# Moving the second norm's gain multiply from GpSimd to VectorE, and reordering ScalarE's writes of the normalised rows before the expert phase

A Trainium2 kernel in raw Bass, reviewed for correctness before it was run.

## The reference

~~~python
import jax, jax.numpy as jnp
from jax import lax
import numpy as np
D_MODEL = 1024
BATCH = 1
SEQ = 256
DEPTH = 1
DEC_BATCH = 8
DEC_SEQ = 1
PAST_LEN = 2048
PAGE_SIZE = 128
N_META = 16
CONV_WIDTH = 31
D_CONV = D_MODEL
N_RET_HEADS = 4
RET_DK = D_MODEL // N_RET_HEADS
RET_DV = 2 * RET_DK
D_QK = N_RET_HEADS * RET_DK
D_V = N_RET_HEADS * RET_DV
CHUNK = 128
ROPE_BASE = 10000.0
N_GROUPS = 4
EXPERTS_PER_GROUP = 4
N_EXPERTS = N_GROUPS * EXPERTS_PER_GROUP
TOP_K_INNER = 2
D_EXPERT = D_MODEL // 2
EPS = 1e-6
D_IN = 2 * D_CONV + 2 * D_QK + 2 * D_V + 2 * D_MODEL
kernel_name = 'hybrid_conv_retention_hmoe_step'
def _rmsnorm(x, g):
    xf = x.astype(jnp.float32)
    y = xf * lax.rsqrt(jnp.mean(xf * xf, -1, keepdims=True) + EPS)
    return (y * g.astype(jnp.float32)).astype(x.dtype)
def _rotary(x, pos):
    half = x.shape[-1] // 2
    freqs = jnp.power(ROPE_BASE, -jnp.arange(half, dtype=jnp.float32) / half)
    ang = pos.astype(jnp.float32)[:, None] * freqs[None, :]
    cos = jnp.cos(ang)[None, :, None, :]
    sin = jnp.sin(ang)[None, :, None, :]
    xf = x.astype(jnp.float32)
    x1, x2 = xf[..., :half], xf[..., half:]
    return jnp.concatenate([x1 * cos - x2 * sin, x1 * sin + x2 * cos], -1)
def _ret_log_gamma():
    return jnp.log(1.0 - jnp.exp2(-5.0 - jnp.arange(N_RET_HEADS, dtype=jnp.float32)))
def _retention_chunk(q, k, v, S, lg):
    L = q.shape[1]
    idx = jnp.arange(L, dtype=jnp.float32)
    diff = idx[:, None] - idx[None, :]
    dmat = jnp.where((diff >= 0)[None], jnp.exp(jnp.maximum(diff, 0.0)[None] * lg[:, None, None]), 0.0)
    scores = jnp.einsum('bihd,bjhd->bhij', q, k) * dmat[None]
    o = jnp.einsum('bhij,bjhe->bihe', scores, v)
    q_dec = q * jnp.exp((idx[:, None] + 1.0) * lg[None, :])[None, :, :, None]
    o = o + jnp.einsum('bihd,bhde->bihe', q_dec, S)
    k_dec = k * jnp.exp((L - 1.0 - idx)[:, None] * lg[None, :])[None, :, :, None]
    S_new = jnp.exp(L * lg)[None, :, None, None] * S + jnp.einsum('bjhd,bjhe->bhde', k_dec, v)
    return o, S_new
def _retention(q, k, v, S0, n_lead):
    lg = _ret_log_gamma()
    outs = []
    S = S0
    if n_lead > 0:
        o, S = _retention_chunk(q[:, :n_lead], k[:, :n_lead], v[:, :n_lead], S, lg)
        outs.append(o)
        q, k, v = q[:, n_lead:], k[:, n_lead:], v[:, n_lead:]
    B, T = q.shape[0], q.shape[1]
    n_full = T // CHUNK
    if n_full > 0:
        Tf = n_full * CHUNK
        def to_chunks(a):
            return jnp.swapaxes(a[:, :Tf].reshape(B, n_full, CHUNK, *a.shape[2:]), 0, 1)
        def step(S, qkv):
            o, S = _retention_chunk(qkv[0], qkv[1], qkv[2], S, lg)
            return S, o
        S, o = lax.scan(step, S, (to_chunks(q), to_chunks(k), to_chunks(v)))
        outs.append(jnp.swapaxes(o, 0, 1).reshape(B, Tf, N_RET_HEADS, RET_DV))
        q, k, v = q[:, Tf:], k[:, Tf:], v[:, Tf:]
    if q.shape[1] > 0:
        o, S = _retention_chunk(q, k, v, S, lg)
        outs.append(o)
    return jnp.concatenate(outs, 1), S
def _mixer(h, S0, buf0, pos, n_lead, w_in, b_gates, conv_w, conv_b, conv_ln_g, conv_ln_b,
           w_conv_out, ret_gn_g, w_ret_out, w_o):
    B, T, _ = h.shape
    proj = h @ w_in
    sizes = [D_CONV, D_CONV, D_QK, D_QK, D_V, D_V, D_MODEL, D_MODEL]
    offs, acc = [], 0
    for s in sizes[:-1]:
        acc += s
        offs.append(acc)
    glu_a, glu_b, q, k, v, g_ret, gate_a, gate_b = jnp.split(proj, offs, axis=-1)
    u = glu_a * jax.nn.sigmoid(glu_b)
    ext = jnp.concatenate([buf0.astype(u.dtype), u], axis=1)
    buf_new = ext[:, ext.shape[1] - (CONV_WIDTH - 1):]
    c = lax.conv_general_dilated(ext, conv_w[:, None, :].astype(ext.dtype), window_strides=(1,),
                                 padding='VALID', dimension_numbers=('NWC', 'WIO', 'NWC'),
                                 feature_group_count=D_CONV) + conv_b
    cf = c.astype(jnp.float32)
    mu = jnp.mean(cf, -1, keepdims=True)
    var = jnp.mean(jnp.square(cf - mu), -1, keepdims=True)
    cn = (cf - mu) * lax.rsqrt(var + EPS) * conv_ln_g.astype(jnp.float32) + conv_ln_b.astype(jnp.float32)
    y_a = jax.nn.silu(cn).astype(h.dtype) @ w_conv_out
    qh = _rotary(q.reshape(B, T, N_RET_HEADS, RET_DK), pos)
    kh = _rotary(k.reshape(B, T, N_RET_HEADS, RET_DK), pos) * (RET_DK ** -0.5)
    vh = v.reshape(B, T, N_RET_HEADS, RET_DV).astype(jnp.float32)
    o, S_new = _retention(qh, kh, vh, S0.astype(jnp.float32), n_lead)
    omu = jnp.mean(o, -1, keepdims=True)
    ovar = jnp.mean(jnp.square(o - omu), -1, keepdims=True)
    on = ((o - omu) * lax.rsqrt(ovar + EPS)).reshape(B, T, D_V) * ret_gn_g.astype(jnp.float32)
    y_b = (on * jax.nn.silu(g_ret.astype(jnp.float32))).astype(h.dtype) @ w_ret_out
    g_a = jax.nn.sigmoid(gate_a + b_gates[:D_MODEL])
    g_b = jax.nn.sigmoid(gate_b + b_gates[D_MODEL:])
    out = (g_a * y_a + g_b * y_b) @ w_o
    return out.astype(h.dtype), S_new.astype(S0.dtype), buf_new.astype(buf0.dtype)
def _hier_moe(h, w_coarse, b_coarse, w_fine, b_fine, w_gate_e, w_up_e, w_down_e):
    B, T, D = h.shape
    t = h.reshape(B * T, D)
    cprob = jax.nn.softmax((t @ w_coarse + b_coarse).astype(jnp.float32), axis=-1)
    g_sel = jnp.argmax(cprob, axis=-1)
    p_g = jnp.take_along_axis(cprob, g_sel[:, None], axis=1)[:, 0]
    fl = (t @ w_fine + b_fine).astype(jnp.float32).reshape(B * T, N_GROUPS, EXPERTS_PER_GROUP)
    sel = jnp.take_along_axis(fl, g_sel[:, None, None], axis=1)[:, 0]
    vals, idx = lax.top_k(sel, TOP_K_INNER)
    w = jax.nn.softmax(vals, axis=-1)
    eid = g_sel[:, None] * EXPERTS_PER_GROUP + idx
    comb = p_g[:, None] * jnp.sum(w[..., None] * jax.nn.one_hot(eid, N_EXPERTS, dtype=jnp.float32), axis=1)
    hg = jnp.einsum('nd,edf->nef', t, w_gate_e)
    hu = jnp.einsum('nd,edf->nef', t, w_up_e)
    act = jax.nn.silu(hg) * hu * comb[:, :, None].astype(hg.dtype)
    out = jnp.einsum('nef,efd->nd', act, w_down_e)
    return out.reshape(B, T, D).astype(h.dtype)
def _layer(x, S0, buf0, pos, n_lead, norm_mix_g, w_in, b_gates, conv_w, conv_b, conv_ln_g, conv_ln_b,
           w_conv_out, ret_gn_g, w_ret_out, w_o, norm_ffn_g, w_coarse, b_coarse, w_fine, b_fine,
           w_gate_e, w_up_e, w_down_e):
    h = _rmsnorm(x, norm_mix_g)
    mix, S_new, buf_new = _mixer(h, S0, buf0, pos, n_lead, w_in, b_gates, conv_w, conv_b, conv_ln_g,
                                 conv_ln_b, w_conv_out, ret_gn_g, w_ret_out, w_o)
    x = x + mix
    x = x + _hier_moe(_rmsnorm(x, norm_ffn_g), w_coarse, b_coarse, w_fine, b_fine, w_gate_e, w_up_e, w_down_e)
    return x, S_new, buf_new
def setup_inputs(seed: int = 0) -> dict:
    key = jax.random.key(seed)
    ks = jax.random.split(key, 32)
    def nrm(k, shape, scale):
        return jax.random.normal(k, shape, jnp.float32) * scale
    L = DEPTH
    return {
        'x_prompt': nrm(ks[0], (BATCH, SEQ, D_MODEL), 1.0),
        'x_sample': nrm(ks[1], (DEC_BATCH, DEC_SEQ, D_MODEL), 1.0),
        'state_ret': nrm(ks[2], (L, DEC_BATCH, N_RET_HEADS, RET_DK, RET_DV), 0.5),
        'state_conv': nrm(ks[3], (L, DEC_BATCH, CONV_WIDTH - 1, D_CONV), 0.5),
        'meta_tokens': nrm(ks[4], (N_META, D_MODEL), 1.0),
        'norm_mix_g': 1.0 + nrm(ks[5], (L, D_MODEL), 0.02),
        'w_in': nrm(ks[6], (L, D_MODEL, D_IN), D_MODEL ** -0.5),
        'b_gates': nrm(ks[7], (L, 2 * D_MODEL), 0.02),
        'conv_w': nrm(ks[8], (L, CONV_WIDTH, D_CONV), CONV_WIDTH ** -0.5),
        'conv_b': nrm(ks[9], (L, D_CONV), 0.02),
        'conv_ln_g': 1.0 + nrm(ks[10], (L, D_CONV), 0.02),
        'conv_ln_b': nrm(ks[11], (L, D_CONV), 0.02),
        'w_conv_out': nrm(ks[12], (L, D_CONV, D_MODEL), D_CONV ** -0.5),
        'ret_gn_g': 1.0 + nrm(ks[13], (L, D_V), 0.02),
        'w_ret_out': nrm(ks[14], (L, D_V, D_MODEL), D_V ** -0.5),
        'w_o': nrm(ks[15], (L, D_MODEL, D_MODEL), D_MODEL ** -0.5),
        'norm_ffn_g': 1.0 + nrm(ks[16], (L, D_MODEL), 0.02),
        'w_coarse': nrm(ks[17], (L, D_MODEL, N_GROUPS), D_MODEL ** -0.5),
        'b_coarse': nrm(ks[18], (L, N_GROUPS), 0.01),
        'w_fine': nrm(ks[19], (L, D_MODEL, N_EXPERTS), D_MODEL ** -0.5),
        'b_fine': nrm(ks[20], (L, N_EXPERTS), 0.01),
        'w_gate_e': nrm(ks[21], (L, N_EXPERTS, D_MODEL, D_EXPERT), D_MODEL ** -0.5),
        'w_up_e': nrm(ks[22], (L, N_EXPERTS, D_MODEL, D_EXPERT), D_MODEL ** -0.5),
        'w_down_e': nrm(ks[23], (L, N_EXPERTS, D_EXPERT, D_MODEL), D_EXPERT ** -0.5),
        'norm_final_g': 1.0 + nrm(ks[24], (D_MODEL,), 0.02),
    }
def reference(x_prompt, x_sample, state_ret, state_conv, meta_tokens, norm_mix_g, w_in, b_gates, conv_w,
              conv_b, conv_ln_g, conv_ln_b, w_conv_out, ret_gn_g, w_ret_out, w_o, norm_ffn_g, w_coarse,
              b_coarse, w_fine, b_fine, w_gate_e, w_up_e, w_down_e, norm_final_g):
    Bp = x_prompt.shape[0]
    meta = jnp.broadcast_to(meta_tokens[None].astype(x_prompt.dtype), (Bp, N_META, D_MODEL))
    yp = jnp.concatenate([meta, x_prompt], axis=1)
    pos_p = jnp.arange(yp.shape[1], dtype=jnp.float32)
    pos_s = PAST_LEN + jnp.arange(x_sample.shape[1], dtype=jnp.float32)
    ys = x_sample
    zero_S = jnp.zeros((Bp, N_RET_HEADS, RET_DK, RET_DV), state_ret.dtype)
    zero_buf = jnp.zeros((Bp, CONV_WIDTH - 1, D_CONV), state_conv.dtype)
    sp, bp, ss, bs = [], [], [], []
    for l in range(DEPTH):
        lp = (norm_mix_g[l], w_in[l], b_gates[l], conv_w[l], conv_b[l], conv_ln_g[l], conv_ln_b[l],
              w_conv_out[l], ret_gn_g[l], w_ret_out[l], w_o[l], norm_ffn_g[l], w_coarse[l], b_coarse[l],
              w_fine[l], b_fine[l], w_gate_e[l], w_up_e[l], w_down_e[l])
        yp, s1, b1 = _layer(yp, zero_S, zero_buf, pos_p, N_META, *lp)
        ys, s2, b2 = _layer(ys, state_ret[l], state_conv[l], pos_s, 0, *lp)
        sp.append(s1)
        bp.append(b1)
        ss.append(s2)
        bs.append(b2)
    y_prompt = _rmsnorm(yp, norm_final_g)[:, N_META:]
    y_sample = _rmsnorm(ys, norm_final_g)
    new_state_ret_prompt = jnp.stack(sp, 0)
    new_state_conv_prompt = jnp.stack(bp, 0)
    new_state_ret_sample = jnp.stack(ss, 0)
    new_state_conv_sample = jnp.stack(bs, 0)
    return (y_prompt, y_sample, new_state_ret_prompt, new_state_conv_prompt, new_state_ret_sample, new_state_conv_sample)
_drawn_inputs = setup_inputs
def setup_inputs(seed=0):
    import zlib
    import numpy as np
    out = dict(_drawn_inputs(seed))
    spreads = {}
    factors = {'b_gates': 8.0,
     'conv_ln_g': 19.187,
     'conv_ln_b': 18.75,
     'ret_gn_g': 21.54,
     'b_coarse': 22.365,
     'b_fine': 31.529,
     'norm_final_g': 7.822,
     'norm_ffn_g': 5.113}
    for name, (base, spread) in spreads.items():
        noise = np.random.default_rng([zlib.crc32(name.encode()), seed]).standard_normal(out[name].shape)
        drawn = base * np.exp(spread * noise) if base else spread * noise
        out[name] = __import__('jax').numpy.asarray(drawn.astype(out[name].dtype))
    for name, factor in factors.items():
        out[name] = (out[name] * factor).astype(out[name].dtype)
    return out
~~~

## The kernel before

This version passed the check below.

Parts that the change does not touch are left out, as marked.

~~~python
import concourse.bass as bass
from concourse import mybir
from contextlib import ExitStack
import numpy as np
D = 1024
KT = D // 128
SEQ, NMETA, NSAMP = 256, 16, 8
TP = NMETA + SEQ
T = TP + NSAMP
TOKENS = [(0, 128), (128, 128), (256, T - 256)]
ARRIVAL = (0, 2, 1)
NH, DK, DV = 4, 256, 512
ET = NH * DV // 128
CW = 31
PAD = CW - 1
UW = PAD + T
NE, NG, DE = 16, 4, 512
PAST = 2048
EPS = 1e-6
GAMMA = [1.0 - 2.0 ** (-5 - h) for h in range(NH)]
CAP = 128
N = T - NMETA
MT = [(0, 128), (128, 128), (256, N - 256)]
OUT = slice(NMETA, T)
ROUNDS = -(-N // CAP)
BANKS = 7
WS = 3
RS = 5
ES = 4
LOOK = 3
ABSENT = 2048
LAST = (NE - 2, NE - 1)
PAR = {}
# ... lines 34 to 38 left out
NPAR = _n
CON = {}
# ... lines 41 to 45 left out
NCON = _n
FIRST_CON = 129
VEC = {"par": (0, NPAR), "cw": (NPAR, KT * CW), "wr": (NPAR + KT * CW, KT * 20), "br": (NPAR + KT * CW + KT * 20, 20)}
NVEC = NPAR + KT * CW + KT * 20 + 20
def laid_out_vectors(inputs):
    A = {n: np.asarray(a) for n, a in inputs.items()}
# ... lines 52 to 61 left out
    put("br", np.tile(np.concatenate([A["b_coarse"][0], A["b_fine"][0]]), (128, 1)))
    return v
def laid_out_tokens(inputs):
    A = {n: np.asarray(inputs[n]) for n in ("meta_tokens", "x_prompt", "x_sample")}
# ... lines 66 to 68 left out
MCON = {"before": 0, "ones": 128, "iota": 256, "rank4": 384, "rank16": 388, "rows": 404}
NMCON = 404 + 18
# ... lines 71 to 106 left out
UNITS = []
# ... lines 108 to 113 left out
NMIX = len(UNITS)
NCM = NMIX // 2
EXPERT_CHUNKS = []
# ... lines 117 to 121 left out
NCE = len(EXPERT_CHUNKS)
CHUNK_AT = {_c: _k for _k, _c in enumerate(EXPERT_CHUNKS)}
UNIT = {_u: _w for _w, _u in enumerate(UNITS)}
FIRST = {}
for _w, _u in enumerate(UNITS):
    FIRST.setdefault(_u[0], _w)
GRET = FIRST["gret"]
STEP0 = FIRST["v"] + 5
SLOTS = 5
STEPS = 22
LN_SUM, LN_MEAN, LN_VAR, LN_SIG, LN_OUT = (FIRST["cout"] - n for n in (11, 9, 6, 5, 5))
QUOTA = [(LN_SUM + 1, 0), (FIRST["ret"], 4), (STEP0 + 15, 1), (STEP0, 4), (FIRST["v"], 4), (FIRST["q"], 2), (4, 3), (0, 0)]
ON_AT = [max(STEP0 + 15 + f // 2, GRET + 1 + f) for f in range(ET)]
NCHUNK = NCM + NCE
def raw_slot(c):
    return c % WS if c < NCM else (c - NCM + WS) % RS
RAW_BEFORE, RAW_COUNT = {}, {}
# ... lines 139 to 167 left out
TILES = []
UNIT_TILE = {}
FINAL = [(2, 0), (0, 0), (1, 0), (2, 1), (0, 1), (1, 1)]
# ... lines 171 to 251 left out
TILE = {}
# ... lines 253 to 264 left out
def build(nc, A, W, L, H2, YD, C, C2, O):
    f32, f32r = mybir.dt.float32, mybir.dt.float32r
    ALU, ACT, AX = mybir.AluOpType, mybir.ActivationFunctionType, mybir.AxisListType
    ctx = ExitStack()
    with ctx:
        def sb(name, shape, dt=f32):
            return ctx.enter_context(nc.sbuf_tensor(name, shape, dt))
        def sem(name):
            return ctx.enter_context(nc.semaphore(name))
# ... lines 274 to 287 left out
        ssq2 = sb("ssq2", [128, 3, 2])
        rs2 = sb("rs2", [128, 3])
        pick = sb("pick", [56, NSAMP], f32r)
        wrg = sb("wrg", [128, KT, 20])
        mixer = [("v_0", [128, 3, DV], f32), ("P", [128, 432], f32), ("v_3", [128, 3, DV], f32), ("k_tok", [128, 2, DK], f32), ("k_two", [80, DK], f32r),
                 ("v_1", [128, 3, DV], f32), ("v_2", [128, 3, DV], f32), ("v_two", [80, 2, DV], f32r), ("osb", [128, DV], f32)]
        with ExitStack() as mx:
            def mo(sets):
                out, most = {}, 0
                for s in sets:
                    size = 0
                    with ExitStack() as inner:
                        for n, shape, dt in s:
                            out[n] = inner.enter_context(nc.sbuf_tensor(n, shape, dt))
                            size += -(-int(np.prod(shape[1:])) * 4 // 32) * 32
                    most = max(most, size)
                mx.enter_context(nc.sbuf_tensor(f"hold_{s[0][0]}", [128, most // 4], f32))
                return out
            RH = mo([[("h_hi", [128, KT, T], f32r), ("h_lo", [128, KT, T], f32r)]])
# ... lines 307 to 316 left out
            u = mx.enter_context(nc.sbuf_tensor("u", [128, KT, UW], f32))
            csamp = mx.enter_context(nc.sbuf_tensor("csamp", [128, KT, NSAMP], f32))
            R6 = mo([[("qk", [128, 2, 2, T], f32)], [("gsq", [128, 4, T], f32)]])
            R7 = mo([[("rot", [128, 2, 2, T], f32)], [("S_five", [128, 2, DV], f32)]])
            S_out = mx.enter_context(nc.sbuf_tensor("S_out", [128, 2, DV], f32))
            qm = mx.enter_context(nc.sbuf_tensor("qm", [128, KT, NSAMP, NSAMP], f32))
            utok = S_out
        with ExitStack() as me:
            def mt(name, shape, dt=f32):
                return me.enter_context(nc.sbuf_tensor(name, shape, dt))
# ... lines 327 to 344 left out
            Q = mt("Q", [128, 2, 3, CAP])
            room([ring_hi[0], ring_lo[0], ring_hi[1], ring_lo[1], Q], hs * 2)
            raw += [mt(f"raw{i}", [128, 2048]) for i in range(WS, RS)]
            xk = mt("xk", [128, 3, D])
            mcon = mt("mcon", [128, NMCON])
            Y = mt("Y", [128, 2, D])
            xg = mt("xg", [128, 2, D])
            VW = mt("VW", [128, 2, 3, NE])
# ... lines 353 to 356 left out
        with ExitStack() as me:
            me.enter_context(nc.sbuf_tensor("over_early", [128, n_early // 4], f32))
            h2 = me.enter_context(nc.sbuf_tensor("h2", [128, 3, D], f32))
        YY_CHUNKS = (NCE - 5, NCE - 4, NCE - 3)
# ... lines 361 to 363 left out
        ring_hi[2], ring_lo[2] = w_hi[:, 1:3, :].rearrange("p a n -> p (a n)"), w_lo[:, 1:3, :].rearrange("p a n -> p (a n)")
        g_b, gf_b = Y[:, 0, :], xg[:, 0, :]
        h_hi, h_lo = RH["h_hi"], RH["h_lo"]
        v_tok, k_tok, k_two, P, osb, v_two = [R1[f"v_{h}"] for h in range(NH)], R1["k_tok"], R1["k_two"], R1["P"], R1["osb"], R1["v_two"]
# ... lines 368 to 373 left out
        banks = [ctx.enter_context(nc.psum_tensor(f"bank{i}", [128, 512], f32)) for i in range(8)]
# ... lines 375 to 407 left out
        m_ready, mhi_ready, mlo_ready = sem("m_ready"), sem("mhi_ready"), sem("mlo_ready")
        cc_ready, csq_ready, cz_ready, chi_ready, clo_ready, csig_ready = (sem(n) for n in ("cc_ready", "csq_ready", "cz_ready", "chi_ready", "clo_ready", "csig_ready"))
        conv_step, osb_ready, rot_ready, x2_ready = sem("conv_step"), sem("osb_ready"), sem("rot_ready"), sem("x2_ready")
        ex_ready, d_ready, member_ready, pos_ready = (sem(n) for n in ("ex_ready", "d_ready", "member_ready", "pos_ready"))
        ssq_ready, std2_ready, wrg_ready, h2_ready, A_ready = (sem(n) for n in (
            "ssq_ready", "std2_ready", "wrg_ready", "h2_ready", "A_ready"))
        idx_ready, half_used, xhi_ready, aThi_ready = (sem(n) for n in ("idx_ready", "half_used", "xhi_ready", "aThi_ready"))
        chunk_hi, chunk_lo = sem("chunk_hi"), sem("chunk_lo")
        h2_out, mcon_in, g_in, zero_ready, count_ready = (sem(n) for n in ("h2_out", "mcon_in", "g_in", "zero_ready", "count_ready"))
        xg_in = [sem(f"xg_in{i}") for i in range(2)]
        y_out = [sem(f"y_out{i}") for i in range(2)]
        yy_in = [sem(f"yy_in{i}") for i in range(3)]
        hs_ready, gf_in, csum_ready, csamp_done, ga_ready, cdev_ready, khi_ready, klo_ready = sem("hs_ready"), sem("gf_in"), sem("csum_ready"), sem("csamp_done"), sem("ga_ready"), sem("cdev_ready"), sem("khi_ready"), sem("klo_ready")
        zeroed, vw_ready, q_ready, yhi_last, ylo_last, fin_ready, sum_done = (sem(n) for n in (
            "zeroed", "vw_ready", "q_ready", "yhi_last", "ylo_last", "fin_ready", "sum_done"))
        fin_t, fin_y, fin_ssq, fin_std, fin_h = (sem(n) for n in ("fin_t", "fin_y", "fin_ssq", "fin_std", "fin_h"))
        def state(n):
            return S_five if n % SLOTS == 4 else S_ring[:, n % SLOTS]
        def all_stored(e):
            for i in range(SLOTS):
                e.wait_ge(S_stored[i], 16 * len(range(i, 32, SLOTS)))
        def bank(name):
            return banks[TILE[name][0] % BANKS]
        def seen(e, name):
            e.wait_ge(tile_ready, TILE[name][0] + 1)
        def evacuated(e, name):
            _, f, k = TILE[name]
            if f == "F":
                e.wait_ge(fin_y, 3)
            else:
                e.wait_ge({"A": act_freed, "D": dve_freed, "K": klo_ready, "L": ylo_last}[f], k)
        def unit_used(e, w):
            e.wait_ge(tile_ready, UNIT_TILE[w] + 1)
# ... lines 441 to 482 left out
        def _(sp):
            for tt in ARRIVAL:
                t0, nt = TOKENS[tt]
                sp.dma_start(x_tok[0:nt, tt, :], L["tokens"][t0:t0 + nt]).then_inc(x_in[tt], 16)
            def load_weights(c):
                before = RAW_BEFORE[c]
                if before is None and c >= NCM:
                    sp.wait_ge(clo_ready, KT)
                elif before is not None:
                    if before < NCM:
                        sp.wait_ge(lo_ready, 2 * before + 2)
                    else:
                        sp.wait_ge(chunk_lo, before - NCM + 1)
                src = W[c if c < NCM else NCM + (c - NCM) % NCE]
                sp.dma_start(raw[raw_slot(c)][:, :], src).then_inc(raw_in[raw_slot(c)], 16)
            for c in range(NCM + RS + 2):
                load_weights(c)
            for tt, (t0, nt) in enumerate(MT):
                sp.wait_ge(h2_ready, tt + 1)
                sp.dma_start(H2[t0:t0 + nt, :], h2[0:nt, tt, :]).then_inc(h2_out, 16)
            for c in range(NCM + RS + 2, NCM + NCE):
                load_weights(c)
            def rows_back(rd):
                for i in range(2):
                    sp.wait_ge(y_out[i], scattered(rd + 1))
                for n, tt in enumerate((2, 0, 1)):
                    t0, nt = MT[tt]
                    sp.wait_ge(chunk_lo, NCE * rd + (YY_CHUNKS[n] + 1 if not rd else NCE))
                    sp.dma_start(yy[tt][0:nt, :, :], YD[2 * t0:2 * (t0 + nt), :].rearrange("(t c) d -> t c d", c=2)).then_inc(yy_in[tt], 16)
            rows_back(0)
            def more(r):
                sp.wait_ge(sum_done, 3 * r)
                for c in range(NCM + r * NCE, NCM + (r + 1) * NCE):
                    load_weights(c)
                rows_back(r)
            later_rounds(sp, fullest(sp), more)
            seen(sp, ("xp", NE - 1, 1, 0))
            sp.dma_start(gf_b, L["norm_final"]).then_inc(gf_in, 16)
            for n, tt in enumerate((2, 0, 1)):
                sp.wait_ge(fin_h, 2 * n + 2)
                if tt == 2:
                    sp.dma_start(O["y_sample"][:, 0, :], xk[0:8, 2, :]).then_inc(y_stored, 16)
                else:
                    sp.dma_start(O["y_prompt"][0, tt * 128:(tt + 1) * 128], xk[:, tt, :]).then_inc(y_stored, 16)
            sp.wait_ge(y_stored, 16 * 3)
            all_stored(sp)
            for i in range(2):
                sp.wait_ge(Sp_stored[i], 16 * NH)
        @block.gpsimd
        def _(pool):
# ... lines 533 to 568 left out
            pool.wait_ge(clo_ready, KT)
            pool.dma_start(mcon[:, :], C2).then_inc(mcon_in, 16)
            pool.dma_start(g_b, L["norm_ffn"]).then_inc(g_in, 16)
            for i in range(2):
                pool.memset(xg[:, i, :], 0.0).then_inc(zero_ready, 1)
            def clear_rows(rd):
                pool.wait_ge(zero_ready, 2 * rd + 2)
                for i in range(0, 2 * N, CAP):
                    k = min(CAP, 2 * N - i)
                    pool.dma_start(YD[i:i + k, :], xg[0:k, (i // CAP) % 2, :]).then_inc(zeroed, 16)
                pool.wait_ge(zeroed, 16 * -(-2 * N // CAP) * (rd + 1))
            clear_rows(0)
            pool.wait_ge(g_in, 16)
            for tt, (t0, nt) in enumerate(MT):
                pool.wait_ge(hs_ready, 2 * tt + 2)
                pool.tensor_tensor(h2[0:nt, tt, :], h2[0:nt, tt, :], g_b[0:nt, :], ALU.mult).then_inc(h2_ready, 1)
            pool.wait_ge(h2_out, 16 * 3)
            def gather(e, rd):
                pool.indirect_dma_start(xg[:, e % 2, :], None, H2, bass.IndirectOffsetOnAxis(ap=idx[:, e:e + 1], axis=0),
                                        bounds_check=N - 1, oob_is_err=False).then_inc(xg_in[e % 2], 16)
            def scatter(e, rd):
                evacuated(pool, ("dn", e, 1, rd))
                pool.indirect_dma_start(YD, bass.IndirectOffsetOnAxis(ap=idx[:, NE + e:NE + e + 1], axis=0), Y[:, e % 2, :], None,
                                        bounds_check=2 * N - 1, oob_is_err=False).then_inc(y_out[e % 2], 16)
            def experts_pool(rd):
                if rd:
                    seen(pool, ("xp", NE - 1, 1, rd - 1))
                    for tt in range(3):
# ... lines 597 to 612 left out
        def _(act):
# ... lines 614 to 626 left out
            def hi_chunk(k):
# ... lines 628 to 630 left out
                act.activation(ring_view(ring_hi, k), raw[raw_slot(c)][:, :].rearrange("p (k n) -> p k n", k=4),
                               ACT.Copy).then_inc(chunk_hi, 1)
            def squares(half):
                for tt, (t0, nt) in enumerate(MT):
                    seen(act, ("xk", half, tt))
                    n_sq = 3 * half + tt
                    if n_sq >= 2:
                        act.wait_ge(ssq_ready, n_sq - 1)
                    act.activation(sgm[0:nt, n_sq % 2, :], bank(("xk", half, tt))[0:nt, :], ACT.Square,
                                   accum_out=ssq2[0:nt, tt, half:half + 1]).then_inc(ssq_ready, 1)
            def free(ins):
                ins.then_inc(act_freed, 1)
            def scaled(n):
                act.wait_ge(S_in[n % SLOTS], 16 * (n // SLOTS + 1))
                v = state(n)[:, :, :].rearrange("p t e -> p (t e)")
                act.activation(v, v, ACT.Copy, scale=GAMMA[n // 8]).then_inc(S_scaled, 1)
            act.dma_start(con[:, 0:FIRST_CON], C[:, 0:FIRST_CON]).then_inc(ident_in, 16)
            act.dma_start(vec[:, :], L["vectors"]).then_inc(vec_in, 16)
# ... lines 649 to 651 left out
            for tt in ARRIVAL:
                nt = TOKENS[tt][1]
                act.wait_ge(x_in[tt], 16)
                link(act.activation(xs_tok[0:nt, tt, :], x_tok[0:nt, tt, :], ACT.Square, accum_out=ssq[0:nt, tt:tt + 1]))
                act.activation(std[0:nt, tt:tt + 1], ssq[0:nt, tt:tt + 1], ACT.Sqrt, scale=1.0 / D,
                               bias=eps[0:nt, :]).then_inc(std0_ready, 1)
            act.dma_start(con[:, FIRST_CON:NCON], C[:, FIRST_CON:NCON]).then_inc(con_in, 16)
            hi(0)
            act.wait_ge(vec_in, 16)
            for f in range(KT):
                seen(act, ("xt", f))
                act.activation(h_hi[:, f, :], bank(("xt", f))[:, 0:T], ACT.Copy,
                               scale=par[:, PAR["norm_mix"] + f:PAR["norm_mix"] + f + 1]).then_inc(hhi_ready, 1)
            hi(1)
            act.activation(pick[:, :], ident[0:56, 64:72], ACT.Copy).then_inc(pick_ready, 1)
# ... lines 667 to 669 left out
            for w in range(NMIX):
# ... lines 671 to 675 left out
                if w == LN_MEAN + 1:
                    all_stored(act)
                    for hf in range(2):
                        act.wait_ge(cdev_ready, hf + 1)
                        act.activation(ln_sq[:, 4 * hf:4 * hf + 4, OUT], conv[:, 4 * hf:4 * hf + 4, OUT], ACT.Square).then_inc(csq_ready, 1)
                for f in [f for f in range(ET) if ON_AT[f] == w]:
# ... lines 682 to 694 left out
                if s in ("q", "k"):
# ... lines 696 to 700 left out
                    free(act.activation(qk[:, p % 2, i % 2, cols], bank(("m", w))[:, cols], ACT.Copy,
                                        scale=1.0 if s == "q" else DK ** -0.5))
                if s == "v":
                    if i == 0:
# ... lines 705 to 743 left out
                if STEP0 <= w < STEP0 + STEPS:
# ... lines 745 to 756 left out
                    if k < 16 and k % 4 == 0:
                        h = k // 4
                        for tt in range(2):
                            seen(act, ("kt", h, 0))
                            ins = act.activation(k_tok[:, tt, :], bank(("kt", h, 0))[:, tt * DK:tt * DK + DK], ACT.Copy,
                                                 scale=kdecay[:, tt, h:h + 1])
                        free(ins)
                        seen(act, ("kt", h, 1))
                        for q in (32, 0):
                            act.activation(k_two[q:q + 16, :], bank(("kt", h, 1))[0:16, 0:DK], ACT.Copy,
                                           scale=kdecay[0:16, 2, h:h + 1]).then_inc(khi_ready, 1)
                    if k < 16 and k % 4 == 1:
                        h = k // 4
# ... lines 770 to 820 left out
                if w == FIRST["cout"]:
                    evacuated(act, ("m", w - 1))
                    act.activation(ga[:, :, OUT], ga[:, :, OUT], ACT.Sigmoid).then_inc(ga_ready, 1)
                if LN_SIG <= w < LN_SIG + 4:
                    act.wait_ge(cz_ready, 1)
                    for f in range(2 * (w - LN_SIG), 2 * (w - LN_SIG) + 2):
                        g = par[:, PAR["ln_g"] + f:PAR["ln_g"] + f + 1]
                        b = par[:, PAR["ln_b"] + f:PAR["ln_b"] + f + 1]
                        act.activation(ln_sq[:, f, OUT], conv[:, f, OUT], ACT.Silu, scale=g, bias=b).then_inc(csig_ready, 1)
                if LN_OUT < w <= LN_OUT + 4:
                    for f in range(2 * (w - LN_OUT - 1), 2 * (w - LN_OUT)):
# ... lines 832 to 834 left out
                    squares(0)
                    hi_chunk(0)
                if w == FIRST["wo"] + 5:
                    hi_chunk(1)
                if w == NMIX - 1:
                    hi_chunk(2)
            act.wait_ge(mcon_in, 16)
            act.activation(count_r[:, :], mcon[:, 0:256], ACT.Copy).then_inc(count_ready, 1)
            act.activation(warm[:, 1:2], eps[0:1, :], ACT.Sqrt)
            squares(1)
            act.wait_ge(std2_ready, 1)
            act.activation(rs2[:, :], rs2[:, :], ACT.Sqrt, scale=1.0 / D, bias=eps).then_inc(std2_ready, 1)
            act.wait_ge(std2_ready, 3)
            for tt, (t0, nt) in enumerate(MT):
                evacuated(act, ("xk", 0, tt))
                for half, rows in enumerate((xk[0:nt, tt, 0:512], bank(("xk", 1, tt))[0:nt, :])):
                    act.activation(h2[0:nt, tt, 512 * half:512 * half + 512], rows, ACT.Copy, scale=rs2[0:nt, tt:tt + 1]).then_inc(hs_ready, 1)
            for tt, (t0, nt) in enumerate(MT):
                free(act.activation(xk[0:nt, tt, 512:1024], bank(("xk", 1, tt))[0:nt, :], ACT.Copy))
            act.activation(warm[:, 3:4], eps[0:1, :], ACT.Exp)
            act.wait_ge(ex_ready, 1)
            act.activation(rt[:, :, 0:4], rt[:, :, 0:4], ACT.Exp).then_inc(ex_ready, 1)
            act.wait_ge(d_ready, 1)
            act.activation(rt[:, :, 8:9], rt[:, :, 8:9], ACT.Exp).then_inc(d_ready, 1)
            act.activation(warm[:, 4:5], eps[0:1, :], ACT.Silu)
            def x_parts(e, rd):
                for hf in range(2):
                    seen(act, ("xp", e, hf, rd))
                    act.activation(x_hi[:, e % 2, 4 * hf:4 * hf + 4, :],
                                   bank(("xp", e, hf, rd))[:, :].rearrange("p (k c) -> p k c", k=4), ACT.Copy).then_inc(xhi_ready, 1)
            def experts_act(rd):
                n_e = rd * NE
                at = {"k": 0}
                def ahead():
                    if at["k"] + LOOK < NCE:
                        hi_chunk(rd * NCE + at["k"] + LOOK)
                    at["k"] += 1
                for i in range(0 if rd else LOOK, LOOK):
                    hi_chunk(rd * NCE + i)
                x_parts(0, rd)
                for e in range(NE + 1):
# ... lines 876 to 894 left out
                    if e > 0:
                        for j in range(2):
# ... lines 897 to 900 left out
                            if rd == 0 and e - 1 in LAST:
                                seen(act, ("dn", e - 1, j, rd))
                                act.activation(x_hi[:, (e - 1) % 2, 4 * j:4 * j + 4, :].rearrange("p k c -> p (k c)"), y, ACT.Copy,
                                               scale=w_s).then_inc(yhi_last, 1)
                                continue
                            if j == 0 and g >= 3:
                                act.wait_ge(y_out[(e - 1) % 2], 16 * ((g - 1) // 2 - (1 if rd else 0)))
                            seen(act, ("dn", e - 1, j, rd))
                            free(act.activation(Y[:, (e - 1) % 2, j * 512:(j + 1) * 512], y, ACT.Copy, scale=w_s))
            def again(rd):
                experts_act(rd)
# ... lines 912 to 916 left out
            for n, tt in enumerate((2, 0, 1)):
                nt = MT[tt][1]
                act.wait_ge(fin_y, n + 1)
                act.activation(yy[tt][0:nt, 0, :], xk[0:nt, tt, :], ACT.Square, accum_out=ssq2[0:nt, tt, 0:1]).then_inc(fin_ssq, 1)
                act.wait_ge(fin_ssq, n + 1)
                act.activation(rs2[0:nt, tt:tt + 1], ssq2[0:nt, tt, 0:1], ACT.Sqrt, scale=1.0 / D,
                               bias=eps[0:nt, :]).then_inc(fin_std, 1)
        @block.vector
        def _(dve):
# ... lines 926 to 933 left out
                if w >= NMIX:
                    return
                dve.wait_ge(hi_ready, w + 1)
                dve.tensor_tensor(part_view(w_lo, w), raw_view(w), part_view(w_hi, w).bitcast(f32), ALU.subtract).then_inc(lo_ready, 1)
            def lo_chunk(k):
                dve.wait_ge(chunk_hi, k + 1)
                dve.tensor_tensor(ring_view(ring_lo, k), raw[raw_slot(NCM + k)][:, :].rearrange("p (k n) -> p k n", k=4),
                                  ring_view(ring_hi, k).bitcast(f32), ALU.subtract).then_inc(chunk_lo, 1)
            def by_token(half):
                for tt, (t0, nt) in enumerate(MT):
                    dve.wait_ge(ssq_ready, 3 * half + tt + 1)
                    free(dve.tensor_copy(xk[0:nt, tt, half * 512:(half + 1) * 512], bank(("xk", half, tt))[0:nt, :]))
            def halved(src):
                n = KT
                while n > 1:
                    n //= 2
                    ins = dve.tensor_tensor(ln_sq[:, 0:n, OUT], src[:, 0:n, OUT], src[:, n:2 * n, OUT], ALU.add)
                    src = ln_sq
                    if n > 1:
                        link(ins)
                ins.then_inc(csum_ready, 1)
            convs = []
            for p in range(4):
                for t in range(CW):
                    convs += [(2 * p, t), (2 * p + 1, t)]
# ... lines 959 to 998 left out
            for w in range(NMIX):
# ... lines 1000 to 1037 left out
                if s == "cout":
                    seen(dve, ("m", w))
                    dve.wait_ge(ga_ready, 1)
                    free(dve.tensor_tensor(ga[:, i, OUT], bank(("m", w))[:, OUT], ga[:, i, OUT], ALU.mult))
                    evacuated(dve, ("m", w))
# ... lines 1043 to 1081 left out
                if STEP0 <= w < STEP0 + STEPS:
# ... lines 1083 to 1108 left out
                    if k < 16 and k % 4 == 0:
                        h = k // 4
                        dve.wait_ge(khi_ready, 2 * h + 2)
                        dve.scalar_tensor_tensor(out=k_two[64:80, :], in0=bank(("kt", h, 1))[0:16, 0:DK], scalar=kdecay[0:16, 2, h:h + 1],
                                                 in1=k_two[0:16, :].bitcast(f32), op0=ALU.mult, op1=ALU.subtract).then_inc(klo_ready, 1)
                    if k >= 6 and (k - 6) % 4 == 0 and k <= 18:
                        h = (k - 6) // 4
# ... lines 1116 to 1130 left out
                if 0 < w - STEP0 <= KT:
                    f = w - STEP0 - 1
                    dve.scalar_tensor_tensor(out=conv[:, f, TP:T], in0=u[:, f, PAD + TP:UW], scalar=cw[:, f, CW - 1:CW],
                                             in1=csamp[:, f, :], op0=ALU.mult, op1=ALU.add).then_inc(csamp_done, 1)
                if w == LN_SUM:
                    conv_steps(len(convs))
                    all_stored(dve)
                    dve.wait_ge(csamp_done, KT)
                    dve.wait_ge(conv_step, KT * CW)
                    halved(conv)
                if w == LN_MEAN:
                    seen(dve, ("lm",))
                    mb = bank(("lm",))[:, OUT].rearrange("p (a t) -> p a t", a=1).broadcast_to([128, 4, N])
                    for hf in range(2):
                        dve.tensor_tensor(conv[:, 4 * hf:4 * hf + 4, OUT], conv[:, 4 * hf:4 * hf + 4, OUT], mb, ALU.subtract).then_inc(cdev_ready, 1)
                    dve.wait_ge(cdev_ready, 2)
                    free(dve.nop())
                if w == LN_MEAN + 1:
                    dve.wait_ge(csq_ready, 2)
                    halved(ln_sq)
                if w == LN_VAR:
                    evacuated(dve, ("lv",))
                    link(dve.reciprocal(rstd[:, OUT], rstd[:, OUT]))
                    rb = rstd[:, OUT].rearrange("p (a t) -> p a t", a=1).broadcast_to([128, KT, N])
                    dve.tensor_tensor(conv[:, :, OUT], conv[:, :, OUT], rb, ALU.mult).then_inc(cz_ready, 1)
                    dve.wait_ge(cz_ready, 1)
                if LN_OUT < w <= LN_OUT + 4:
                    for f in range(2 * (w - LN_OUT - 1), 2 * (w - LN_OUT)):
                        dve.wait_ge(chi_ready, f + 1)
                        dve.tensor_tensor(c_lo[:, f, OUT], ln_sq[:, f, OUT], c_hi[:, f, OUT].bitcast(f32), ALU.subtract).then_inc(clo_ready, 1)
            dve.wait_ge(ssq_ready, 6)
            dve.tensor_tensor(rs2[:, :], ssq2[:, :, 0], ssq2[:, :, 1], ALU.add).then_inc(std2_ready, 1)
            seen(dve, ("lg", 1))
            b = bank(("lg", 1))
            dve.tensor_tensor(lg[:, 0:2, :], b[:, 0:40].rearrange("p (t n) -> p t n", t=2), lg0[:, 0:2, :], ALU.add)
            free(dve.tensor_tensor(lg[0:8, 2, :], b[0:8, 40:60], lg0[0:8, 2, :], ALU.add))
            dve.wait_ge(std2_ready, 2)
            dve.reciprocal(rs2[:, :], rs2[:, :]).then_inc(std2_ready, 1)
            dve.wait_ge(std2_ready, 3)
            link(dve.tensor_tensor(lg[:, :, :], lg[:, :, :], rs2[:, :].rearrange("p (t a) -> p t a", a=1).broadcast_to([128, 3, 20]), ALU.mult))
            link(dve.tensor_tensor(lg[:, :, :], lg[:, :, :], br.rearrange("p (a n) -> p a n", a=1).broadcast_to([128, 3, 20]), ALU.add))
            dve.wait_ge(mcon_in, 16)
            rank4, rank16 = (mcon[:, MCON[f"rank{n}"]:MCON[f"rank{n}"] + n].rearrange("p (a k) -> p a k", a=1).broadcast_to([128, 3, n])
# ... lines 1174 to 1195 left out
            dve.tensor_tensor(dd, v2, v1, ALU.subtract).then_inc(d_ready, 1)
            rows = mcon[:, MCON["rows"]:MCON["rows"] + 12].rearrange("p (c v t) -> p c v t", c=2, v=2)
            for c in range(2):
                for v in range(2):
                    dve.tensor_tensor(V_[:, c, :, v, :], o12[:, c, :, :],
                                      rows[:, c, v, :].rearrange("p (t a) -> p t a", a=1).broadcast_to([128, 3, NE]), ALU.mult)
            seen(dve, ("pos",))
            b = bank(("pos",))
# ... lines 1204 to 1210 left out
            def places(rd):
# ... lines 1212 to 1217 left out
                if rd == 0:
                    for tt, (_, nt) in enumerate(MT):
                        dve.scalar_tensor_tensor(out=pl[0:nt, :, tt], in0=psrc[0:nt, tt, LAST[0]:NE], scalar=1.0,
                                                 in1=member.bitcast(f32)[0:nt, tt, LAST[0]:NE], op0=ALU.add, op1=ALU.mult)
# ... lines 1222 to 1307 left out
            def row_sum(rd, tt, part):
# ... lines 1309 to 1312 left out
                else:
                    dve.tensor_tensor(xk[0:nt, tt, :], xk[0:nt, tt, :], yy[tt][0:nt, 0, :], ALU.add).then_inc(sum_done, 1)
            def last_added(n, tt, j):
                nt = MT[tt][1]
# ... lines 1317 to 1329 left out
            def scaled(n, tt):
                nt = MT[tt][1]
                dve.wait_ge(fin_std, n + 1)
                dve.reciprocal(rs2[0:nt, tt:tt + 1], rs2[0:nt, tt:tt + 1]).then_inc(fin_h, 1)
                dve.wait_ge(fin_h, 2 * n + 1)
                dve.scalar_tensor_tensor(out=xk[0:nt, tt, :], in0=xk[0:nt, tt, :], scalar=rs2[0:nt, tt:tt + 1], in1=gf_b[0:nt, :],
# ... lines 1336 to 1349 left out
            later_rounds(dve, count, again)
            dve.wait_ge(gf_in, 16)
            for k, tt in enumerate((2, 0, 1)):
                scaled(k, tt)
        @block.tensor
        def _(pe):
# ... lines 1356 to 1394 left out
            turn(1)
            def turn_over(n):
                for i in range(n):
                    pe.matmul(o_samp[:, :], ident, con[:, 0:512], start=i == 0, stop=i == n - 1)
            def to_tokens(half):
                pe.wait_ge(wrg_ready, 1)
                outs = [opened(("xk", half, tt)) for tt in range(3)]
# ... lines 1402 to 1427 left out
            for w in range(NMIX):
# ... lines 1429 to 1555 left out
                if w == LN_MEAN:
                    pe.wait_ge(csum_ready, 1)
                    b = opened(("lm",))
                    done(pe.matmul(b[:, OUT], cst("mean_d"), ln_sq[:, 0, OUT], start=True, stop=True))
                if w == LN_VAR:
                    pe.wait_ge(csum_ready, 2)
                    b = opened(("lv",))
                    done(pe.matmul(b[:, OUT], cst("mean_d"), ln_sq[:, 0, OUT], start=True, stop=True))
            evacuated(pe, ("m", NMIX - 2))
            to_tokens(1)
            turn_over(4)
            pe.wait_ge(member_ready, 1)
            pe.wait_ge(count_ready, 1)
            b = opened(("pos",))
            before, ones = count_r[:, 0:128], count_r[:, 128:256]
            for tt, (_, nt) in enumerate(MT):
                for k in range(tt + 1):
                    nk = MT[k][1]
                    lhs = before if k == tt else ones
                    pe.matmul(b[0:nt, tt * NE:(tt + 1) * NE], lhs[0:nk, 0:nt], member[0:nk, k, :], start=k == 0, stop=k == tt)
            for k, (_, nk) in enumerate(MT):
                ins = pe.matmul(b[:, 3 * NE:4 * NE], ones[0:nk, :], member[0:nk, k, :], start=k == 0, stop=k == 2)
            done(ins)
            turn_over(4)
            def find(rd):
                pe.wait_ge(A_ready, rd + 1)
                b = opened(("idx", rd))
                for c in range(2):
                    for tt, (_, nt) in enumerate(MT):
                        ins = pe.matmul(b[:, 0:2 * NE], A_[0:nt, c, tt, :], V_[0:nt, c, tt, :, :].rearrange("p v e -> p (v e)"),
                                        start=c == 0 and tt == 0, stop=c == 1 and tt == 2)
                done(ins)
            def weigh(rd):
                pe.wait_ge(vw_ready, 1)
                b = opened(("ws", rd))
                for c in range(2):
                    for tt, (_, nt) in enumerate(MT):
                        ins = pe.matmul(b[:, 0:NE], A_[0:nt, c, tt, :].bitcast(f32), VW[0:nt, c, tt, :],
                                        start=c == 0 and tt == 0, stop=c == 1 and tt == 2)
                done(ins)
            def last_places():
                pe.wait_ge(q_ready, 1)
                for i in range(2):
                    b = opened(("pt", i))
                    for tt, (t0, nt) in enumerate(MT):
                        ins = pe.transpose(b[:, t0:t0 + nt], Q[0:nt, i, tt, :], ident[0:nt, 0:nt])
                    done(ins)
            def last_part(i, tt, j):
                t0, nt = MT[tt]
                b = o_samp if (tt, j) == (1, 1) else bank(("fin", tt, j))
                for n_y, y in enumerate((x_hi, x_lo)):
# ... lines 1607 to 1626 left out
            def experts_pe(rd):
                find(rd)
                if not rd:
                    turn_over(2)
                weigh(rd)
                if not rd:
                    last_places()
                    turn_over(1)
                to_features(0, rd)
                if not rd:
                    turn_over(1)
                for e in range(NE + 1):
                    if e < NE:
# ... lines 1640 to 1687 left out
_INS = ["state_ret", "state_conv"]
_WEIGHTS = ["w_in", "w_conv_out", "w_ret_out", "w_o", "w_gate_e", "w_up_e", "w_down_e"]
_OUTS = [("y_prompt", (1, SEQ, D)), ("y_sample", (NSAMP, 1, D)), ("ret_prompt", (1, 1, NH, DK, DV)),
         ("conv_prompt", (1, 1, PAD, D)), ("ret_sample", (1, NSAMP, NH, DK, DV)), ("conv_sample", (1, NSAMP, PAD, D))]
def kernel(**inputs):
# ... lines 1693 to 1700 left out
    W = nc.dram_tensor("weights", w.shape, _mybir.dt.from_np(w.dtype), kind="ExternalInput").ap()
    for name in _INS:
        a = _np.ascontiguousarray(inputs[name])
        arrays[f"in_{name}"] = a
        A[name] = nc.dram_tensor(f"in_{name}", a.shape, _mybir.dt.from_np(a.dtype), kind="ExternalInput").ap()
    tokens = laid_out_tokens(inputs)
    state = _np.asarray(inputs["state_conv"])[0].reshape(NSAMP * PAD, D)
    L = {}
    for name, a in (("tokens", tokens), ("tokens_t", by_feature(tokens[NMETA:])), ("state_conv_t", by_feature(state)),
                    ("vectors", laid_out_vectors(inputs)),
                    ("norm_ffn", _np.tile(_np.asarray(inputs["norm_ffn_g"]).reshape(1, D), (128, 1))),
                    ("norm_final", _np.tile(_np.asarray(inputs["norm_final_g"]).reshape(1, D), (128, 1)))):
        arrays[name] = a
        L[name] = nc.dram_tensor(name, a.shape, _mybir.dt.from_np(a.dtype), kind="ExternalInput").ap()
    c = constants()
    arrays["constants"] = c
    C = nc.dram_tensor("constants", c.shape, _mybir.dt.from_np(c.dtype), kind="ExternalInput").ap()
    for name, shape in _OUTS:
        O[name] = nc.dram_tensor(f"out_{name}", shape, _mybir.dt.float32, kind="ExternalOutput").ap()
    c2 = moe_constants()
    arrays["moe_constants"] = c2
    C2 = nc.dram_tensor("moe_constants", c2.shape, _mybir.dt.from_np(c2.dtype), kind="ExternalInput").ap()
    H2 = nc.dram_tensor("h2_rows", (N, D), _mybir.dt.float32).ap()
    YD = nc.dram_tensor("y_rows", (2 * N, D), _mybir.dt.float32).ap()
# ... lines 1725 to 1728 left out
~~~

## The change

The rows fed to the experts are x times the FFN gain times 1/rms. The change takes the gain multiply off GpSimd and gives it to VectorE, which forms x·g before the rms is known. The first halves are parked in `Y[:, 1]` and `Q`, which are free at that time, and the second halves go straight from PSUM into `h2`. ScalarE then only scales by `rs2` into `h2`, after the router's first exponential, and frees the PSUM banks later. The filler matmuls on TensorE are cut to match the shorter wait.

~~~diff
--- before.py
+++ after.py
@@ -416,12 +416,15 @@
         h2_out, mcon_in, g_in, zero_ready, count_ready = (sem(n) for n in ("h2_out", "mcon_in", "g_in", "zero_ready", "count_ready"))
         xg_in = [sem(f"xg_in{i}") for i in range(2)]
         y_out = [sem(f"y_out{i}") for i in range(2)]
         yy_in = [sem(f"yy_in{i}") for i in range(3)]
-        hs_ready, gf_in, csum_ready, csamp_done, ga_ready, cdev_ready, khi_ready, klo_ready = sem("hs_ready"), sem("gf_in"), sem("csum_ready"), sem("csamp_done"), sem("ga_ready"), sem("cdev_ready"), sem("khi_ready"), sem("klo_ready")
+        hg_ready, gf_in, csum_ready, csamp_done, ga_ready, cdev_ready, khi_ready, klo_ready = sem("hg_ready"), sem("gf_in"), sem("csum_ready"), sem("csamp_done"), sem("ga_ready"), sem("cdev_ready"), sem("khi_ready"), sem("klo_ready")
         zeroed, vw_ready, q_ready, yhi_last, ylo_last, fin_ready, sum_done = (sem(n) for n in (
             "zeroed", "vw_ready", "q_ready", "yhi_last", "ylo_last", "fin_ready", "sum_done"))
         fin_t, fin_y, fin_ssq, fin_std, fin_h = (sem(n) for n in ("fin_t", "fin_y", "fin_ssq", "fin_std", "fin_h"))
+        def first_half(tt):
+            nt = MT[tt][1]
+            return Q[0:nt, :, :, :].rearrange("p a t s -> p (a t s)")[:, 0:512] if tt == 2 else Y[0:nt, 1, 512 * tt:512 * tt + 512]
         def state(n):
             return S_five if n % SLOTS == 4 else S_ring[:, n % SLOTS]
         def all_stored(e):
             for i in range(SLOTS):
@@ -497,9 +500,9 @@
                 sp.dma_start(raw[raw_slot(c)][:, :], src).then_inc(raw_in[raw_slot(c)], 16)
             for c in range(NCM + RS + 2):
                 load_weights(c)
             for tt, (t0, nt) in enumerate(MT):
-                sp.wait_ge(h2_ready, tt + 1)
+                sp.wait_ge(h2_ready, 2 * tt + 2)
                 sp.dma_start(H2[t0:t0 + nt, :], h2[0:nt, tt, :]).then_inc(h2_out, 16)
             for c in range(NCM + RS + 2, NCM + NCE):
                 load_weights(c)
             def rows_back(rd):
@@ -577,12 +580,8 @@
                     k = min(CAP, 2 * N - i)
                     pool.dma_start(YD[i:i + k, :], xg[0:k, (i // CAP) % 2, :]).then_inc(zeroed, 16)
                 pool.wait_ge(zeroed, 16 * -(-2 * N // CAP) * (rd + 1))
             clear_rows(0)
-            pool.wait_ge(g_in, 16)
-            for tt, (t0, nt) in enumerate(MT):
-                pool.wait_ge(hs_ready, 2 * tt + 2)
-                pool.tensor_tensor(h2[0:nt, tt, :], h2[0:nt, tt, :], g_b[0:nt, :], ALU.mult).then_inc(h2_ready, 1)
             pool.wait_ge(h2_out, 16 * 3)
             def gather(e, rd):
                 pool.indirect_dma_start(xg[:, e % 2, :], None, H2, bass.IndirectOffsetOnAxis(ap=idx[:, e:e + 1], axis=0),
                                         bounds_check=N - 1, oob_is_err=False).then_inc(xg_in[e % 2], 16)
@@ -843,21 +842,22 @@
             act.activation(warm[:, 1:2], eps[0:1, :], ACT.Sqrt)
             squares(1)
             act.wait_ge(std2_ready, 1)
             act.activation(rs2[:, :], rs2[:, :], ACT.Sqrt, scale=1.0 / D, bias=eps).then_inc(std2_ready, 1)
-            act.wait_ge(std2_ready, 3)
-            for tt, (t0, nt) in enumerate(MT):
-                evacuated(act, ("xk", 0, tt))
-                for half, rows in enumerate((xk[0:nt, tt, 0:512], bank(("xk", 1, tt))[0:nt, :])):
-                    act.activation(h2[0:nt, tt, 512 * half:512 * half + 512], rows, ACT.Copy, scale=rs2[0:nt, tt:tt + 1]).then_inc(hs_ready, 1)
-            for tt, (t0, nt) in enumerate(MT):
-                free(act.activation(xk[0:nt, tt, 512:1024], bank(("xk", 1, tt))[0:nt, :], ACT.Copy))
             act.activation(warm[:, 3:4], eps[0:1, :], ACT.Exp)
             act.wait_ge(ex_ready, 1)
             act.activation(rt[:, :, 0:4], rt[:, :, 0:4], ACT.Exp).then_inc(ex_ready, 1)
+            act.wait_ge(std2_ready, 3)
+            act.wait_ge(hg_ready, 6)
+            for tt, (t0, nt) in enumerate(MT):
+                for half, rows in enumerate((first_half(tt), h2[0:nt, tt, 512:1024])):
+                    act.activation(h2[0:nt, tt, 512 * half:512 * half + 512], rows, ACT.Copy, scale=rs2[0:nt, tt:tt + 1]).then_inc(h2_ready, 1)
             act.wait_ge(d_ready, 1)
             act.activation(rt[:, :, 8:9], rt[:, :, 8:9], ACT.Exp).then_inc(d_ready, 1)
             act.activation(warm[:, 4:5], eps[0:1, :], ACT.Silu)
+            for tt, (t0, nt) in enumerate(MT):
+                act.wait_ge(hg_ready, 3 + tt + 1)
+                free(act.activation(xk[0:nt, tt, 512:1024], bank(("xk", 1, tt))[0:nt, :], ACT.Copy))
             def x_parts(e, rd):
                 for hf in range(2):
                     seen(act, ("xp", e, hf, rd))
                     act.activation(x_hi[:, e % 2, 4 * hf:4 * hf + 4, :],
@@ -942,8 +942,12 @@
             def by_token(half):
                 for tt, (t0, nt) in enumerate(MT):
                     dve.wait_ge(ssq_ready, 3 * half + tt + 1)
                     free(dve.tensor_copy(xk[0:nt, tt, half * 512:(half + 1) * 512], bank(("xk", half, tt))[0:nt, :]))
+                dve.wait_ge(g_in, 16)
+                for tt, (t0, nt) in enumerate(MT):
+                    evacuated(dve, ("xk", half, tt))
+                    dve.tensor_tensor(first_half(tt), xk[0:nt, tt, 0:512], g_b[0:nt, 0:512], ALU.mult).then_inc(hg_ready, 1)
             def halved(src):
                 n = KT
                 while n > 1:
                     n //= 2
@@ -1157,8 +1161,11 @@
                 if LN_OUT < w <= LN_OUT + 4:
                     for f in range(2 * (w - LN_OUT - 1), 2 * (w - LN_OUT)):
                         dve.wait_ge(chi_ready, f + 1)
                         dve.tensor_tensor(c_lo[:, f, OUT], ln_sq[:, f, OUT], c_hi[:, f, OUT].bitcast(f32), ALU.subtract).then_inc(clo_ready, 1)
+            for tt, (t0, nt) in enumerate(MT):
+                seen(dve, ("xk", 1, tt))
+                dve.tensor_tensor(h2[0:nt, tt, 512:1024], bank(("xk", 1, tt))[0:nt, :], g_b[0:nt, 512:1024], ALU.mult).then_inc(hg_ready, 1)
             dve.wait_ge(ssq_ready, 6)
             dve.tensor_tensor(rs2[:, :], ssq2[:, :, 0], ssq2[:, :, 1], ALU.add).then_inc(std2_ready, 1)
             seen(dve, ("lg", 1))
             b = bank(("lg", 1))
@@ -1575,9 +1582,9 @@
                     pe.matmul(b[0:nt, tt * NE:(tt + 1) * NE], lhs[0:nk, 0:nt], member[0:nk, k, :], start=k == 0, stop=k == tt)
             for k, (_, nk) in enumerate(MT):
                 ins = pe.matmul(b[:, 3 * NE:4 * NE], ones[0:nk, :], member[0:nk, k, :], start=k == 0, stop=k == 2)
             done(ins)
-            turn_over(4)
+            turn_over(2)
             def find(rd):
                 pe.wait_ge(A_ready, rd + 1)
                 b = opened(("idx", rd))
                 for c in range(2):
~~~

## The check

The check is the build for the chip, then a run in the instruction-level simulator with its race detector on. The run must end, and the outputs must be finite and agree with the reference within bounds. The ways it can end:

A. it passes
B. a data race: two accesses to the same memory (SBUF, PSUM or DRAM) that nothing orders, a PSUM bank conflict among them
C. a semaphore race: a wait that different increments can meet, or an increment or clear that is not ordered with a wait and can change what the wait sees
D. deadlock or hang: instructions wait on each other for ever, whether the build finds the cycle, the simulator stops, or the run times out
E. NaN or inf turns up in an output or on the way
F. wrong values: finite, but they differ from the reference by more than the check allows
G. a read of memory that was never written or still holds another tile's data, or an access out of bounds
H. the build refuses the kernel: no space, an operand or instruction that the hardware rules do not allow, or a check of the builder such as low-precision accumulation
I. the chip stops the program with an error

## The review, before the run

**Semaphore counts**
- `hg_ready` is raised only by VectorE: three times in `by_token(0)` and three times after the mixer loop. ScalarE's `act.wait_ge(hg_ready, 6)` is reachable and exact. The later `3 + tt + 1` waits are already met.
- `h2_ready` is now raised only by ScalarE, two per token tile. `sp.wait_ge(h2_ready, 2 * tt + 2)` matches, because the loops have the same order.
- GpSimd still holds its gathers on `h2_out` 48. `g_in` is now waited on by VectorE, the only engine that reads `g_b`.
- `std2_ready` still runs 1 (VectorE), 2 (ScalarE), 3 (VectorE). `ex_ready` and `d_ready` keep their alternation.

**Deadlock**
- ScalarE now frees the `("xk", 1, tt)` banks after `d_ready` 1. VectorE raises that before `seen(dve, ("pos",))`, and it does not depend on those banks being freed.
- With seven rotating banks, the next users of the three banks should come after `idx` and `ws`. No cycle shows.
- The order of ScalarE's frees is unchanged, so the `act_freed` counts hold.

**Buffers**
- `first_half(0)` and `first_half(1)` fill the two 512-column halves of `Y[:, 1]`. `first_half(2)` uses 8 rows and 512 of Q's 768 columns. The shapes agree.
- The read of `xk` follows `evacuated(dve, ("xk", half, tt))`, so the same-engine read after write is covered.
- ScalarE overwrites `Y` only in the expert phase, after its own reads of it.
- `Q` is rewritten by VectorE for the last experts. That is safe if the write follows the wait for ScalarE's second `d_ready`. TensorE consumes `vw_ready` before `q_ready`, which suggests this, but the lines are not shown.
- `Y[:, 1]` is now written during the `wo` units. Its neighbours `g_b` and `xg` are already written after `clo_ready` KT, so the mixer data beneath is probably dead.
- `h2`'s second half is now written after `xk` half 1 rather than after `lg` 1. This is safe unless `h2` lies over what TensorE still reads for the logits.

**Numerics**
(x·g)·rs replaces (x·rs)·g, which is a rounding difference only. The smaller `turn_over(2)` only drops filler matmuls into `o_samp`.

**Least trusted place: the new VectorE loop over `bank(("xk", 1, tt))`**
- It waits only on `seen(dve, ("xk", 1, tt))`, which is `tile_ready`.
- ScalarE's `squares(1)` reads the same bank, also after only `seen(act, ("xk", half, tt))`. Its `ssq_ready` waits are on its own increments.
- Both instructions cover the same partitions and 512 columns. For tt = 0 and 1 that is all four quadrants; for tt = 2 it is the first.
- VectorE's `dve.wait_ge(ssq_ready, 6)` comes after this loop, and ScalarE's `hg_ready` wait comes after `squares(1)`. Nothing orders the Square against the multiply, in either direction, for any of the three banks.
- `by_token` does it differently: `dve.wait_ge(ssq_ready, 3 * half + tt + 1)` precedes VectorE's read of the same kind of bank.
- The Trainium skill's page "PSUM — Partial Sum Buffer" says two engines on one bank and quadrant at once collide. It includes ScalarE reads against VectorE reads, and says colliding readers mostly get wrong data.
- A byte-level detector that flags only pairs with a write would let this through. One that follows the bank rule would report it. The late free is correct but does not help here.
- Waiting for `ssq_ready` 3 + tt + 1 before each multiply would close it.

Chances: A 0.41, B 0.49, C 0.01, D 0.03, E 0.01, F 0.02, G 0.01, H 0.01, I 0.01.

Forecast: B

## The result

The version failed with a data race.

~~~text
PsumBankConflict: PSUM bank conflict (core 0): Activation READ(bank6) and the earlier DVE READ(bank6) both use PSUM bank 6, partitions 0-31, and nothing orders them: the earlier instruction is DVE instruction #664 and engine Activation is only synchronized with DVE instructions through #663. Two engines may not access one 2048-byte PSUM bank within the same 32-partition quadrant at the same time, reads included and whether or not their bytes overlap (here partitions 0-127 on DVE and 0-127 on Activation): the bank is one single-ported RAM per partition and the hardware does not arbitrate. On trn2 the NEFF runs to completion and NRT reports TRAINIUM_NC_ERROR_TYPE_PSUM_COLLISION (NRT_EXEC_COMPLETED_WITH_ERR, code 1004), a colliding read can return corrupted data and a colliding Activation or DVE write is mostly dropped; measured for every pairing of a PE write, an Activation read or write and a DVE read or write in one block, clean across quadrants and across banks. Order the two with a semaphore wait, or put them on different banks. (neuron-cc's scheduler fences such pairs, in a pass concourse does not run; Tile serializes the accesses to each PSUM bank.)
Prior Instruction I-5302 : DVE TensorTensor wait:S[tile_ready]>=217 out=[dt.float32@h2_set+512:[[3072, 128], [1, 512]]] in=[dt.float32@bank6_set:[[512, 128], [1, 512]], dt.float32@Y_set+512:[[2048, 128], [1, 512]]] op=AluOpType.mult  update:S[hg_ready]++1
Current Instruction I-2332 : ACT Activation wait:S[ssq_ready]>=2 out=[dt.float32@sgm_set+512:[[1024, 128], [1, 512]], dt.float32@ssq2_set+1:[[6, 128], [1, 1]]] in=[dt.float32@bank6_set:[[512, 128], [1, 512]], 0, 1, 0] func=ActivationFunctionType.Square  update:S[ssq_ready]++1
~~~

## The repair

A later version passed the same check. Against the failing version:

~~~diff
--- before.py
+++ after.py
@@ -1156,23 +1156,27 @@
                     evacuated(dve, ("lv",))
                     link(dve.reciprocal(rstd[:, OUT], rstd[:, OUT]))
                     rb = rstd[:, OUT].rearrange("p (a t) -> p a t", a=1).broadcast_to([128, KT, N])
                     dve.tensor_tensor(conv[:, :, OUT], conv[:, :, OUT], rb, ALU.mult).then_inc(cz_ready, 1)
                     dve.wait_ge(cz_ready, 1)
                 if LN_OUT < w <= LN_OUT + 4:
                     for f in range(2 * (w - LN_OUT - 1), 2 * (w - LN_OUT)):
                         dve.wait_ge(chi_ready, f + 1)
                         dve.tensor_tensor(c_lo[:, f, OUT], ln_sq[:, f, OUT], c_hi[:, f, OUT].bitcast(f32), ALU.subtract).then_inc(clo_ready, 1)
-            for tt, (t0, nt) in enumerate(MT):
-                seen(dve, ("xk", 1, tt))
+            def second_half(tt):
+                nt = MT[tt][1]
+                dve.wait_ge(ssq_ready, 3 + tt + 1)
                 dve.tensor_tensor(h2[0:nt, tt, 512:1024], bank(("xk", 1, tt))[0:nt, :], g_b[0:nt, 512:1024], ALU.mult).then_inc(hg_ready, 1)
+            second_half(0)
+            second_half(1)
             dve.wait_ge(ssq_ready, 6)
             dve.tensor_tensor(rs2[:, :], ssq2[:, :, 0], ssq2[:, :, 1], ALU.add).then_inc(std2_ready, 1)
+            second_half(2)
             seen(dve, ("lg", 1))
             b = bank(("lg", 1))
             dve.tensor_tensor(lg[:, 0:2, :], b[:, 0:40].rearrange("p (t n) -> p t n", t=2), lg0[:, 0:2, :], ALU.add)
             free(dve.tensor_tensor(lg[0:8, 2, :], b[0:8, 40:60], lg0[0:8, 2, :], ALU.add))
             dve.wait_ge(std2_ready, 2)
             dve.reciprocal(rs2[:, :], rs2[:, :]).then_inc(std2_ready, 1)
             dve.wait_ge(std2_ready, 3)
             link(dve.tensor_tensor(lg[:, :, :], lg[:, :, :], rs2[:, :].rearrange("p (t a) -> p t a", a=1).broadcast_to([128, 3, 20]), ALU.mult))
             link(dve.tensor_tensor(lg[:, :, :], lg[:, :, :], br.rearrange("p (a n) -> p a n", a=1).broadcast_to([128, 3, 20]), ALU.add))
~~~

## Why

**The fault**

The change gives VectorE a read of PSUM banks that, in the lines shown, only ScalarE read before. The new loop waits for the matmul and for nothing else:

`seen(dve, ("xk", 1, tt))`
`dve.tensor_tensor(h2[0:nt, tt, 512:1024], bank(("xk", 1, tt))[0:nt, :], g_b[0:nt, 512:1024], ALU.mult)`

ScalarE reads the same bank in `squares(1)`, after `seen(act, ("xk", half, tt))`. Both engines are released by the same `tile_ready` value. Two readers released by one producer are ordered against the producer, not against each other.

In the earlier version, the lines shown had ScalarE alone read the three second-half banks: the Square, the scaled copy into `h2` and the freeing copy into `xk`. The bank rule is between two engines, so it did not apply among them.

**The message, decoded**

- The VectorE instruction waits for `tile_ready` 217, so its tile index is 216. `bank` takes the index modulo `BANKS`, and 216 % 7 = 6, which is bank 6.
- Its output `h2_set+512` is token tile 0, columns 512 to 1023. Its second input `Y_set+512` is the second half of `g_b`.
- The ScalarE instruction writes `ssq2_set+1`, which is `ssq2[:, 0, 1]`: tile 0, half 1. That makes `n_sq` 3, so its wait is `ssq_ready` 2 and its scratch row is `3 % 2`, the offset 512 in `sgm`.
- Both cover partitions 0-127 of bank 6. ScalarE is synchronised with VectorE only through instruction #663, and the multiply is #664.

None of the nearby waits closes the gap. The Square's `ssq_ready` wait is met by ScalarE's own increments. `dve.wait_ge(ssq_ready, 6)` stands after the loop. `act.wait_ge(hg_ready, 6)` stands after `squares(1)`. In the simulated run VectorE came first, but nothing made it so.

By reading, tiles 1 and 2 have the same unordered pair. The run stopped at tile 0 and does not show them.

**The repair**

The cure is the line `dve.wait_ge(ssq_ready, 3 + tt + 1)` in `second_half`. Half 1 of tile tt is Square number 3 + tt, counted from zero, so its increment brings `ssq_ready` to 4, 5 or 6. The multiply now starts only after ScalarE's Square has finished reading that bank. This is a real ordering, not a silenced check.

Dropping `seen(dve, ...)` is safe, because the Square itself waited for that tile before raising `ssq_ready`.

ScalarE's later reads of these banks were already ordered. They follow `act.wait_ge(hg_ready, 6)`, which needs all three multiplies.

Turning the loop into a function and placing `second_half(2)` after the `rs2` addition has nothing to do with the race. Tile 2 needs `ssq_ready` 6, which the addition needs too, so the addition is simply issued first and ScalarE gets `std2_ready` earlier. The `hg_ready` total stays at six.

The rest of the change is untouched by the repair and passed with it: the parked halves in `Y` and `Q`, the two increments of `h2_ready` per tile, the late frees and `turn_over(2)`.

**Not settled**

The output shows neither which wait brings ScalarE to #663 nor whether the failing version's values were right. Whether the added wait alone, in the original loop, would pass was not run. The reading gives no reason against it.

## On a chip

Yes, it can do harm whenever the two reads overlap in time. The Trainium skill's page "PSUM — Partial Sum Buffer" reports a ScalarE read against a VectorE read of one bank and quadrant raising PSUM_COLLISION (status 1004), with mostly wrong data for the colliding readers; the tool message names the same error and says that a colliding read can return corrupted data. No chip run of this kernel is shown, so whether the two reads would overlap there is open.

## The review in hindsight

The forecast and the place were both right. The deciding step was asking, for each bank in the new loop, who else reads it, and finding that "Nothing orders the Square against the multiply, in either direction". It also placed the two waits that might have helped: `dve.wait_ge(ssq_ready, 6)` after the loop, and ScalarE's `hg_ready` wait after `squares(1)`. The comparison with `by_token`, which does wait for `ssq_ready`, supplied the missing count, and the remedy it proposed, `ssq_ready` 3 + tt + 1, is the repair's wait.

One weakness is the 0.41 left on a pass. It rested on the idea that "A byte-level detector that flags only pairs with a write would let this through". The description of a data race for this check already says "a PSUM bank conflict among them", so the bank rule was in force, and a demonstrated unordered pair deserved more weight.

## What to carry to other kernels

When a change gives a second engine a read of a PSUM bank, list every other engine that touches that bank while the tile is live, reads included. Two consumers waiting on the same producer semaphore are not ordered against each other by that wait; unless they use different banks or quadrants, one must be ordered after the other's access, for example by a wait, directly or through another engine, for an increment raised by that access. Look at where the existing wait on that increment stands: a wait placed after the new access does not protect it.
